# A change to a kernel

A Trainium2 kernel in raw Bass. Each change is traced through the code before it is run; then its result is given, and at the end why.

## The inputs

From the reference program:

~~~python
D_MODEL = 1024
BATCH = 1
SEQ = 1024
DEPTH = 2
CHUNK = 64
N_META = 16
N_A_LAYERS = DEPTH // 2
N_B_LAYERS = DEPTH - N_A_LAYERS
GDN_HEADS = 8
GDN_HEAD_DIM = 128
GDN_WIDTH = GDN_HEADS * GDN_HEAD_DIM
CONV_WIDTH = 4
SB_HEADS = 16
SB_HEAD_DIM = 64
SB_WIDTH = SB_HEADS * SB_HEAD_DIM
SB_BLOCK = 128
D_FF = -(-(8 * D_MODEL) // (3 * 256)) * 256
GDN_IN_COLS = 4 * GDN_WIDTH + 2 * GDN_HEADS
EPS = 1e-6
kernel_name = "yoco_gdn_stickbreaking_hybrid"
_drawn_inputs = setup_inputs
def setup_inputs(seed: int = 0) -> dict:
    key = jax.random.key(seed)
    ks = jax.random.split(key, 20)
    f32 = jnp.float32
    dense = lambda k, shape, fan_in: jax.random.normal(k, shape, f32) * (fan_in ** -0.5)
    gain = lambda k, shape: 1.0 + 0.02 * jax.random.normal(k, shape, f32)
    dt = jnp.exp(jax.random.uniform(ks[5], (N_A_LAYERS, GDN_HEADS), f32, math.log(1e-3), math.log(1e-1)))
    return {
        "x": jax.random.normal(ks[0], (BATCH, SEQ, D_MODEL), f32),
        "meta_tokens": jax.random.normal(ks[1], (N_META, D_MODEL), f32),
        "gdn_norm_g": gain(ks[2], (N_A_LAYERS, D_MODEL)),
        "gdn_w_in": dense(ks[3], (N_A_LAYERS, D_MODEL, GDN_IN_COLS), D_MODEL),
        "gdn_conv_w": dense(ks[4], (N_A_LAYERS, CONV_WIDTH, 3 * GDN_WIDTH), CONV_WIDTH),
        "gdn_a_log": jnp.log(jax.random.uniform(ks[6], (N_A_LAYERS, GDN_HEADS), f32, 1.0, 16.0)),
        "gdn_dt_bias": dt + jnp.log(-jnp.expm1(-dt)),
        "gdn_onorm_g": gain(ks[7], (N_A_LAYERS, GDN_HEAD_DIM)),
        "gdn_w_out": dense(ks[8], (N_A_LAYERS, GDN_WIDTH, D_MODEL), GDN_WIDTH),
        "kv_norm_g": gain(ks[9], (D_MODEL,)),
        "w_kv": dense(ks[10], (D_MODEL, 2 * SB_WIDTH), D_MODEL),
        "sb_norm_g": gain(ks[11], (N_B_LAYERS, D_MODEL)),
        "sb_w_q": dense(ks[12], (N_B_LAYERS, D_MODEL, SB_WIDTH), D_MODEL),
        "sb_w_o": dense(ks[13], (N_B_LAYERS, SB_WIDTH, D_MODEL), SB_WIDTH),
        "ffn_norm_g": gain(ks[14], (DEPTH, D_MODEL)),
        "ffn_w_gate_up": dense(ks[15], (DEPTH, D_MODEL, 2 * D_FF), D_MODEL),
        "ffn_w_down": dense(ks[16], (DEPTH, D_FF, D_MODEL), D_FF),
        "final_norm_g": gain(ks[17], (D_MODEL,)),
    }
def setup_inputs(seed=0):
    import zlib
    import numpy as np
    out = dict(_drawn_inputs(seed))
    spreads = {}
    factors = {'gdn_onorm_g': 4.438,
     'kv_norm_g': 5.395,
     'sb_norm_g': 8.0,
     'ffn_norm_g': 3.021,
     'final_norm_g': 2.872}
    for name, (base, spread) in spreads.items():
        noise = np.random.default_rng([zlib.crc32(name.encode()), seed]).standard_normal(out[name].shape)
        drawn = base * np.exp(spread * noise) if base else spread * noise
        out[name] = __import__('jax').numpy.asarray(drawn.astype(out[name].dtype))
    for name, factor in factors.items():
        out[name] = (out[name] * factor).astype(out[name].dtype)
    return out
~~~

## The kernel

This version passes the check below. Parts that the changes do not touch are left out, as marked.

~~~python
import concourse.bass as bass
from concourse import mybir
from contextlib import ExitStack
F32 = mybir.dt.float32
F32R = mybir.dt.float32r
BF16 = mybir.dt.bfloat16
ALU = mybir.AluOpType
ACT = mybir.ActivationFunctionType
D = 1024
KT = D // 128
SEQ = 1024
META = 16
L = SEQ + META
# ... lines 14 to 21 left out
BELOW = [(2, 4, 26, 2), (4, 8, 13, 4), (8, 16, 6, 8), (16, 32, 3, 16), (32, 40, 2, 32)]
# ... lines 23 to 27 left out
PAIRS = 8
ALL_CH = [(0, 348), (348, 346), (694, 346)]
SEQ_CH = [(META, 512), (META + 512, 512)]
# ... lines 31 to 33 left out
    def __init__(self, jobs, ring, chunks, prev, mm_jobs=None):
        self.jobs, self.ring, self.chunks, self.nch = jobs, ring, chunks, len(chunks)
# ... lines 36 to 41 left out
P_IN = Phase(32, 4, ALL_CH, None)
P_GO = Phase(8, 4, ALL_CH, P_IN)
P_F0 = Phase(6 * FG, 6, ALL_CH, P_GO, 4 * FG)
P_KV = Phase(16, 4, ALL_CH, P_F0)
P_Q = Phase(8, 4, SEQ_CH, P_KV)
P_O = Phase(8, 4, SEQ_CH, P_Q)
P_F1 = Phase(6 * FG, 6, SEQ_CH, P_O, 4 * FG)
TAKEN0 = {P_IN: 6, P_GO: 102, P_KV: 126, P_Q: 174, P_O: 190}
# ... lines 50 to 56 left out
UNITS = [(h, i) for big in (7, 6, 5, 4) for h in range(2) for i in (big, 7 - big)]
NU = len(UNITS)
# ... lines 59 to 76 left out
TURN_NO = turn_numbers()
def last_turn(U):
    return TURN_NO["P", U, len(TURNS[UNITS[U % NU][1]]) - 1]
def z_place(U):
    u = U % NU
    n = META + 128 * (UNITS[u][1] + 1)
    return (0 if u % 2 == 0 else 2048 - max(n, 512)), n
def down_banks(nch):
    return list(range(2 * nch, 8)) + list(range(nch, 2 * nch))
def trunk(nc, x, meta_tokens, gdn_norm_g, gdn_w_in, gdn_conv_w, gdn_a_log, gdn_dt_bias, gdn_onorm_g,
          gdn_w_out, kv_norm_g, w_kv, sb_norm_g, sb_w_q, sb_w_o, ffn_norm_g, ffn_w_gate_up,
# ... lines 88 to 96 stand in the diff
    w_kvv = w_kv.rearrange("(k p) n -> p k n", p=128)
    w_q = sb_w_q[0].rearrange("(k p) n -> p k n", p=128)
    w_o = sb_w_o[0].rearrange("(k p) n -> p k n", p=128)
    w_gu = [ffn_w_gate_up[i].rearrange("(k p) n -> p k n", p=128) for i in range(2)]
    w_dn = [ffn_w_down[i].rearrange("(t p) n -> t p n", p=128) for i in range(2)]
    ctx = ExitStack()
    with ctx:
        def sem(name):
            return ctx.enter_context(nc.semaphore(name))
        def keep(name, shape, dt=F32):
            return ctx.enter_context(nc.sbuf_tensor(name, shape, dt))
# ... lines 108 to 115 left out
        with ExitStack() as a:
            def over_x(name, shape, dt=F32):
                return a.enter_context(nc.sbuf_tensor(name, shape, dt))
# ... lines 119 to 123 left out
            with ExitStack() as b:
                b.enter_context(nc.sbuf_tensor("xpad", [128, KT, L], F32))
                obuf = b.enter_context(nc.sbuf_tensor("obuf", [128, 2, L], F32))
# ... lines 127 to 139 left out
            gact = over_x("gact", [128, L])
            aact = over_x("aact", [128, L])
            AH = over_x("AH", [128, 2, L], F32R)
            AL = over_x("AL", [128, 2, L], F32R)
            with ExitStack() as b:
                sqb = b.enter_context(nc.sbuf_tensor("sqb", [128, 2, KT, 348], F32))
            with ExitStack() as b:
                gB = b.enter_context(nc.sbuf_tensor("gB", [128, D], F32))
                fo = b.enter_context(nc.sbuf_tensor("fo", [128, 4, D], F32))
                fsq = b.enter_context(nc.sbuf_tensor("fsq", [128, 8], F32))
        with ExitStack() as a:
# ... lines 151 to 171 stand in the diff
            Xqk = head_only("Xqk", [128, 16, C])
            Xv = head_only("Xv", [128, 8, C])
            gBc = head_only("gBc", [128, 8, C])
# ... lines 175 to 178 left out
            onx = head_only("onx", [128, KT, L])
        XH = keep("XH", [128, KT, L], F32R)
        XL = keep("XL", [128, KT, L], F32R)
        with ExitStack() as a:
# ... lines 183 to 185 left out
        with ExitStack() as a:
            def gdn_const(name, shape, dt=F32):
                return a.enter_context(nc.sbuf_tensor(name, shape, dt))
# ... lines 189 to 194 left out
            wabH = gdn_const("wabH", [128, KT, 16], F32R)
            wabL = gdn_const("wabL", [128, KT, 16], F32R)
        with ExitStack() as a:
# ... lines 198 to 212 stand in the diff
            att("tpad", [128, 288])
            set_o = key_query("o")
            dvT1 = att("dvT1", [128, L])
            dV12 = [att(f"dV{i}", [128, 9, 256]) for i in range(2)]
            PB[1] = att("PB1", [128, 1152])
            Psm[1] = att("PS1", [128, 640])
            PTb[1] = att("PTb1", [128, 1056])
            PTs = [att(f"PTs{i}", [128, 544]) for i in range(2)]
        gpad = keep("gpad", [128, 2 * L + 512])
        with ExitStack() as a:
            def core(name, shape, dt=F32):
                return a.enter_context(nc.sbuf_tensor(name, shape, dt))
# ... lines 225 to 227 left out
            NT, Kde, V, U, attn, Qd, Kd = ([None, None] for _ in range(7))
# ... lines 229 to 262 left out
        raw_in = [sem(f"raw_in{s}") for s in range(6)]
        w_gain, w_hi, w_lo, mm_chunk, taken, d_mm, d_add = (sem(n) for n in (
            "w_gain", "w_hi", "w_lo", "mm_chunk", "taken", "d_mm", "d_add"))
        y_hi, y_lo, sq_r, acc_r, ss_r, ssln, r_r = (sem(n) for n in (
            "y_hi", "y_lo", "sq_r", "acc_r", "ss_r", "ssln", "r_r"))
        c_dt = sem("c_dt")
        x_in = [sem(f"x_in{i}") for i in range(3)]
        p_in, cst, cst2, x_tr, x_cpa, x_cpv, p_cp = (sem(n) for n in (
            "p_in", "cst", "cst2", "x_tr", "x_cpa", "x_cpv", "p_cp"))
        ab_in, ab_h, ab_l, ab_mm, ab_cp, sml = (sem(n) for n in (
            "ab_in", "ab_h", "ab_l", "ab_mm", "ab_cp", "sml"))
        conv = sem("conv")
        ob = sem("ob")
        stored = [sem("stored0"), sem("stored1")]
        gate_r, silu_g, gate_2, act_a, act_h, act_l = (sem(n) for n in (
            "gate_r", "silu_g", "gate_2", "act_a", "act_h", "act_l"))
        o_out = [sem(f"o_out{i}") for i in range(4)]
# ... lines 280 to 286 left out
        for n in ("ss kk tr x xu ft ks up op sp oss rn eg dec vt xc mh ml oc orn dm kn nt att u kd r us snew on "
                  "sq m0 lt qk sm2").split():
            cs[n] = [sem(f"c_{n}{g}") for g in range(2)]
        c_load, c_loadv, c_gb, c_gs, c_gate, c_s0, x_hi, x_lo = (sem(n) for n in (
# ... lines 291 to 301 left out
                return t[..., 0:96].rearrange(("p (m w) -> p m w" if len(t.shape) == 2 else "p h (m w) -> p h m w"), w=32)[..., 0:3:2, :]
            return t[..., 0:2 * b * count].rearrange(("p (m w) -> p m w" if len(t.shape) == 2 else "p h (m w) -> p h m w"),
                                                     w=2 * b)[..., 0:b]
# ... lines 305 to 316 stand in the diff
            return dV12[j % 2] if j else dV0
        def P_of(U):
            return (PB, Psm)[U % 2][U // 2 % 2]
# ... lines 320 to 325 left out
        def weights_of(ph, j):
            w = {P_GO: w_go, P_KV: w_kvv, P_Q: w_q, P_O: w_o}[ph]
# ... lines 328 to 330 left out
        TILES = [(0, META, 8)] + [(META + 128 * t, 128, t) for t in range(8)]
# ... lines 332 to 338 left out
        def _(sp):
# ... lines 340 to 349 left out
            sp.dma_start(xin[0:META, 8, :], meta_tokens).then_inc(x_in[0], 16)
# ... lines 351 to 358 left out
            sp.dma_start(alog[:, :], gdn_a_log[0:1, :].broadcast_to([C, 8])).then_inc(c_dt, 16)
            sp.dma_start(dtb[:, :], gdn_dt_bias[0:1, :].broadcast_to([C, 8])).then_inc(c_dt, 16)
            for j in range(4, 4 * GH):
# ... lines 362 to 366 left out
                if j == 30:
                    for b in range(2):
                        sp.wait_ge(stored[b], 8 * QKV)
# ... lines 370 to 372 left out
                    sp.dma_start(gBc[:, :, :], s_g[0:1].broadcast_to([128, 8, C])).then_inc(c_gb, 16)
            for b in range(2):
                sp.wait_ge(stored[b], 16 * 16)
# ... lines 376 to 381 left out
            for c in range(1, NC):
# ... lines 383 to 390 left out
                for g in range(2):
                    sp.wait_ge(cs["tr"][g], c)
# ... lines 393 to 396 left out
            for g in range(2):
                sp.wait_ge(cs["up"][g], NC - 1)
                sp.wait_ge(cs["r"][g], NC - 1)
                sp.wait_ge(cs["att"][g], NC)
# ... lines 401 to 408 left out
            def gate_up(ph, layer, s, col):
                sp.dma_start(slot3(raw[s]), w_gu[layer][:, :, ds(col, 128)]).then_inc(raw_in[s], 16)
            def down_rows(layer, s, row):
                sp.dma_start(raw[s][:, :], w_dn[layer][ds(row, 1)].rearrange("a p n -> p (a n)")).then_inc(raw_in[s], 16)
            def ffn(ph, layer, before):
                nch, DU = ph.nch, 8 * ph.nch
                d0 = 24 * FG * layer
                for s, col in ((0, 0), (1, FF), (2, 128), (3, FF + 128)):
                    sp.wait_ge(mm_chunk, before.mm0 + before.nch * (before.jobs - 3 + s))
# ... lines 418 to 442 left out
            for l in range(4, P_GO.jobs):
# ... lines 444 to 447 left out
            weight(P_KV, 0)
            for l in range(1, 4):
                sp.wait_ge(mm_chunk, P_KV.mm0 - 3 * (3 - l))
                weight(P_KV, l)
            plain(P_KV, 4)
            for l in range(4):
# ... lines 454 to 483 stand in the diff
                weight(P_O, l)
            plain(P_O, 4)
            ffn(P_F1, 1, P_O)
            sp.dma_start(gB[:, :], final_norm_g.rearrange("(a n) -> a n", a=1).broadcast_to([128, D])).then_inc(c_dt, 16)
            for t in range(QB):
                sp.wait_ge(x_cpv, 9 + t + 1)
                sp.dma_start(out[0, t * 128:(t + 1) * 128, :], fo[:, t % 4, :]).then_inc(o_out[t % 4], 16)
# ... lines 491 to 497 stand in the diff
            pool.memset(ident[:, :], 0.0).then_inc(cst, 1)
            pool.memset(negm[:, :], 0.0).then_inc(cst, 1)
# ... lines 500 to 535 left out
            for i, (t0, n, _) in enumerate(TILES):
# ... lines 537 to 540 left out
                pool.tensor_tensor(sqx[:, i % 2, :, 0:n], hT[:, :, t0:t0 + n], hT[:, :, t0:t0 + n], ALU.mult).then_inc(sq_r, 1)
            def squares(h, g):
# ... lines 543 to 546 left out
                pool.tensor_tensor(sq[g][:, :, :].rearrange("p w (h j) -> p w h j", h=HG), src, src,
                                   ALU.mult).then_inc(cs["sq"][g], 1)
            for j, (h, s) in enumerate(IN_JOBS):
                pool.wait_ge(ob, j + 1)
                pool.dma_start(s_in_w[h + s * 8:h + s * 8 + 1].rearrange("t p c j -> p (t c) j"),
                               obuf[:, j % 2, :].rearrange("p (c j) -> p c j", j=C)).then_inc(stored[j % 2], 16)
# ... lines 553 to 562 left out
            def mask(c, k, g):
# ... lines 564 to 568 left out
                if v < 5:
                    n = WIDTH[v]
                    lt = by_head(LT[g][:, 256 * v:256 * v + 256])[:, :, 0:n]
                    _, _, count, width = BELOW[v]
# ... lines 573 to 584 left out
            def decayed(h, g, w):
# ... lines 586 to 590 left out
                pool.tensor_tensor(by_head(dst[:, :]), KQ[g][:, :, w, :], by_head(EG[g][:, :]), ALU.mult).then_inc(cs["qk"][g], 1)
            def fade(t, g):
# ... lines 593 to 598 left out
                pool.tensor_tensor(by_head(S[g][:, :]), by_head(S[g][:, :]),
                                   egl[:, t % 3, HG * g:HG * g + HG].unsqueeze(2).broadcast_to([128, HG, 128]),
                                   ALU.mult).then_inc(cs["sm2"][g], 1)
            for c in range(-1, NC):
                levels, t, h = c >= 0, c - 1, c + 1
                head = h < NC
# ... lines 605 to 640 left out
            def ffn(ph, layer):
# ... lines 642 to 644 left out
                with pool.Fori(0, FG) as g:
                    for t in range(2):
                        for ch, (t0, n) in enumerate(chs):
                            o = slice(t0 - t00, t0 - t00 + n)
                            pool.wait_ge(silu_g, g * (2 * nch) + (a0 + nch * t + ch + 1))
                            pool.tensor_tensor(gact[:, o], gact[:, o], rs[:, t0:t0 + n], ALU.mult).then_inc(gate_2, 1)
            accumulate(P_GO)
            ffn(P_F0, 0)
            for ch, (t0, n) in enumerate(ALL_CH):
# ... lines 654 to 692 stand in the diff
                pool.memset(PTs[h][:, 512:544], 0.0).then_inc(t_zero, 1)
# ... lines 694 to 713 stand in the diff
        def _(act):
            def hi(s, count):
                act.wait_ge(raw_in[s], count)
                act.activation(WH[s][:, :], raw[s][:, :], ACT.Copy).then_inc(w_hi, 1)
            def hi_scaled(s, count):
                act.wait_ge(w_gain, count)
                act.activation(WH[s][:, :], raw[s][:, :], ACT.Copy).then_inc(w_hi, 1)
            def rsqrt(dst, sums, i):
                act.wait_ge(ss_r, i + 1)
                act.activation(dst, sums, ACT.Ln, bias=epsc[:, 0:1], scale=1.0 / D).then_inc(ssln, 1)
# ... lines 724 to 727 left out
            for i, (t0, n, _) in enumerate(TILES):
                act.wait_ge(x_tr, 2 * i + 3)
                act.activation(hT[:, 0:4, t0:t0 + n], PS[:, 2 * (i % 3), :].rearrange("p (k n) -> p k n", k=4)[:, :, 0:n],
                               ACT.Copy).then_inc(x_cpa, 1)
                act.wait_ge(x_cpa, i + 1)
                act.wait_ge(x_cpv, i + 1)
                act.activation(YH[:, :, t0:t0 + n], hT[:, :, t0:t0 + n], ACT.Copy).then_inc(y_hi, 1)
                if i:
                    u0, un, _ = TILES[i - 1]
# ... lines 737 to 743 left out
            act.activation(wabH[:, :, :], wab[:, :, :], ACT.Copy).then_inc(ab_h, 1)
            hi_scaled(2, 3)
            hi_scaled(3, 4)
            def in_job(j):
# ... lines 748 to 750 left out
                else:
                    act.wait_ge(taken, TAKEN0[P_IN] + 3 * (j + 1))
                if j > 1:
                    act.wait_ge(stored[b], 16 * (j // 2))
                act.activation(obuf[:, b, :], cac[:, :], ACT.Silu).then_inc(ob, 1)
                if j + 4 < len(IN_JOBS):
                    hi_scaled(j % 4, j + 5)
            def norms(h, g):
# ... lines 759 to 762 left out
                act.activation(rr[:, :, :], PS[:, b0:b0 + 2, 0:GW], ACT.Ln, bias=epsc[:, 0:1]).then_inc(cs["rn"][g], 1)
# ... lines 764 to 773 left out
            act.activation(t80[1][:, :, :], t80[1][:, :, :], ACT.Ln, bias=epsc[0:C, 1:2]).then_inc(sml, 1)
# ... lines 775 to 816 left out
            def result(t, g):
                act.wait_ge(cs["op"][g], t + 1)
                if t:
                    act.wait_ge(cs["oss"][g], t)
                    act.wait_ge(cs["on"][g], 2 * t)
                act.activation(osq[g][:, :], PS[:, 4 + g + 2 * (t == NC - 1), 0:GW], ACT.Square).then_inc(cs["oc"][g], 1)
                act.activation(o[g][:, :], PS[:, 4 + g + 2 * (t == NC - 1), 0:GW], ACT.Copy).then_inc(cs["oc"][g], 1)
# ... lines 824 to 838 left out
            for c in range(-1, NC + 1):
                levels, t, h = 0 <= c < NC, c - 1, c + 1
                tail, head = 0 <= t, h < NC
# ... lines 842 to 881 left out
            def residual(ph, nxt):
# ... lines 883 to 885 left out
                for l in range(ph.jobs):
                    for ch, (t0, n) in enumerate(ph.chunks):
                        act.wait_ge(taken, TAKEN0[ph] + PLACE[ph][l, ch] + 1)
# ... lines 889 to 898 left out
            def ffn(ph, layer):
# ... lines 900 to 910 left out
                def high(g, t):
                    act.wait_ge(act_a, g * (2 * nch) + (a0 + nch * (t + 1)))
                    act.wait_ge(d_mm, g * DU + d0)
                    act.activation(AH[:, t, 0:W], aact[:, 0:W], ACT.Copy).then_inc(act_h, 1)
# ... lines 915 to 936 left out
            hi_scaled(1, 34)
            last_high(FG - 1, 1)
            act.preload_act_table_set(LOG_EXP)
            for ch, (t0, n) in enumerate(ALL_CH):
                act.wait_ge(d_add, 24 * (FG - 1) + 8 * (ch + 1))
                act.activation(YH[:, :, t0:t0 + n], hT[:, :, t0:t0 + n], ACT.Copy).then_inc(y_hi, 1)
# ... lines 943 to 945 left out
                if ch == 1:
                    hi_scaled(2, 35)
# ... lines 948 to 966 stand in the diff
                if U > 3:
                    act.wait_ge(t_tr, last_turn(U - 4) + 1)
                act.activation(P_of(U)[:, 0:n], PSf[:, z0:z0 + n], ACT.Sigmoid, scale=-0.125).then_inc(t_kp, 1)
            def take_turned(U, g):
                k0, nb = TURNS[UNITS[U % NU][1]][g]
                n = TURN_NO["P", U, g]
                act.wait_ge(t_tr, n + 1)
                if U > 3:
                    act.wait_ge(t_pv, U // 4 * 2 - 1 + U % 2)
                if n == last_turn(U):
                    act.wait_ge(t_zero, 6)
                    act.activation(PT_of(U)[0:META, tail_of(U):tail_of(U) + 32], PS[0:META, 4 + n % 2, 128 * nb + 96:128 * nb + 128], ACT.Copy)
                act.activation(PT_of(U)[:, 128 * k0:128 * (k0 + nb)], PS[:, 4 + n % 2, 0:128 * nb], ACT.Copy).then_inc(t_ca, 1)
            def take_values(j, g):
                k0, nb = V_PARTS[g]
                n = TURN_NO["V", j, g]
                rows = META if g == 2 else 128
                act.wait_ge(t_tr, n + 1)
                act.wait_ge(t_zero, 2 if j == 0 else 10)
                if j > 2:
                    act.wait_ge(t_pv, NU // 2 * (j - 1))
# ... lines 988 to 999 stand in the diff
                take_turned(unit, 0)
                if unit + 3 < PAIRS * NU:
                    kept(unit + 3)
                for g in range(1, parts):
                    take_turned(unit, g)
# ... lines 1005 to 1018 stand in the diff
            result(0)
            residual(P_O, P_F1)
            last_high = ffn(P_F1, 1)
            last_high(FG - 1, 1)
            act.preload_act_table_set(LOG_EXP)
            for t in range(QB):
# ... lines 1025 to 1030 left out
                act.activation(fsq[:, t:t + 1], fsq[:, t:t + 1], ACT.Ln, bias=epsc[:, 0:1], scale=1.0 / D).then_inc(ssln, 1)
# ... lines 1032 to 1034 left out
        def _(dve):
            def lo(s, count):
                dve.wait_ge(w_hi, count)
                dve.tensor_tensor(WL[s][:, :], raw[s][:, :], WH[s][:, :].bitcast(F32), ALU.subtract).then_inc(w_lo, 1)
            def gain(s, col, count):
                dve.wait_ge(raw_in[s], count)
                dve.tensor_tensor(slot3(raw[s]), slot3(raw[s]), pvec[:, col:col + KT].unsqueeze(2).broadcast_to([128, KT, 128]),
                                  ALU.mult).then_inc(w_gain, 1)
# ... lines 1043 to 1046 left out
            def low(i):
                t0, n, _ = TILES[i]
                dve.wait_ge(y_hi, i + 1)
                dve.tensor_tensor(YL[:, :, t0:t0 + n], hT[:, :, t0:t0 + n], YH[:, :, t0:t0 + n].bitcast(F32),
                                  ALU.subtract).then_inc(y_lo, 1)
# ... lines 1052 to 1065 left out
            dve.tensor_tensor(wab[:, :, :], wab[:, :, :], pvec[:, GN:GN + KT].unsqueeze(2).broadcast_to([128, KT, 16]),
                              ALU.mult).then_inc(ab_h, 1)
            lo(1, 2)
            dve.wait_ge(ab_h, 2)
            dve.tensor_tensor(wabL[:, :, :], wab[:, :, :], wabH[:, :, :].bitcast(F32), ALU.subtract).then_inc(ab_l, 1)
# ... lines 1071 to 1074 left out
            for ch, (t0, n) in enumerate(ALL_CH):
                dve.wait_ge(ab_mm, ch + 1)
                dve.wait_ge(r_r, 9)
                dve.tensor_tensor(abT[:, t0:t0 + n], PS[0:16, 3 + ch, 0:n], rsA[0:16, t0:t0 + n], ALU.mult).then_inc(ab_cp, 1)
# ... lines 1079 to 1106 left out
            def unit(h, g):
# ... lines 1108 to 1218 left out
                dve.tensor_tensor(o[g][:, :], o[g][:, :], ro[g][:, :], ALU.mult).then_inc(cs["on"][g], 1)
# ... lines 1220 to 1228 left out
            for c in range(-1, NC + 1):
                levels, t, h = 0 <= c < NC, c - 1, c + 1
                tail, head = 0 <= t, h < NC
# ... lines 1232 to 1313 left out
            def ffn(ph, layer):
# ... lines 1315 to 1327 left out
                def up(g, t):
# ... lines 1329 to 1337 left out
                    dve.tensor_tensor(AL[:, t, 0:W], aact[:, 0:W], AH[:, t, 0:W].bitcast(F32), ALU.subtract).then_inc(act_l, 1)
# ... lines 1339 to 1386 left out
            def result(t):
                z = PS[:, :, :].rearrange("p b n -> p (b n)")[:, 512 * OUT_BANK[t]:512 * OUT_BANK[t] + D]
                if t == 0:
                    dve.wait_ge(c_dt, 48)
                dve.wait_ge(r_r, R_END + t + 1)
                dve.scalar_tensor_tensor(fo[:, t % 4, :], z, fsq[:, t:t + 1], gB[:, :], ALU.mult, ALU.mult).then_inc(x_cpv, 1)
# ... lines 1393 to 1397 left out
                    dve.tensor_tensor(sqb[:, b, 0:w, 0:n], sqb[:, b, 0:w, 0:n], sqb[:, b, w:2 * w, 0:n], ALU.add).then_inc(acc_r, 1)
            def scan(U):
                n = z_place(U)[1]
# ... lines 1401 to 1406 stand in the diff
                squares(1)
                squares(2)
                for l in range(P_KV.jobs + P_Q.jobs):
                    ph, m, b = (P_KV, l, l % 2) if l < P_KV.jobs else (P_Q, l - P_KV.jobs, l % 2)
# ... lines 1411 to 1417 stand in the diff
                            dve.wait_ge(r_r, R0[P_F0] + ch + 1)
                        dve.wait_ge(mm_chunk, ph.mm0 + ph.nch * m + ch + 1)
# ... lines 1420 to 1425 stand in the diff
                        nx = l + 4
                        gain(nx % 4, KVN if nx < P_KV.jobs else SBN, 16 * (P_KV.slot0[nx % 4] + nx // 4 + 1))
# ... lines 1428 to 1430 left out
            def outputs(j, ch):
                dve.wait_ge(t_pv, NU // 2 * j + 8 - ch)
                if j:
                    dve.wait_ge(t_ol, j)
# ... lines 1435 to 1445 stand in the diff
                    lo(u // 2 - 4, P_O.job0 + u // 2 - 3)
            for ch in (1, 0):
                outputs(PAIRS - 1, ch)
                dve.wait_ge(t_oh, PAIRS + 1 - ch)
                cols = slice(META + 512 * ch, META + 512 * ch + 512)
                dve.tensor_tensor(XL[:, PAIRS - 1, cols], oT[:, 512 * ch:512 * ch + 512], XH[:, PAIRS - 1, cols].bitcast(F32),
                                  ALU.subtract).then_inc(t_ol, 1)
# ... lines 1453 to 1457 left out
        def _(pe):
# ... lines 1459 to 1677 left out
            for c in range(-1, NC + 1):
                levels, t, h = 0 <= c < NC, c - 1, c + 1
                tail, head = 0 <= t, h < NC
# ... lines 1681 to 1718 left out
            def residual(ph, nxt):
# ... lines 1720 to 1735 left out
                for ch, (t0, n) in enumerate(nxt.chunks):
                    pe.wait_ge(y_lo, Y0[ph] + 8 + ch)
                    pe.wait_ge(taken, TAKEN0[ph] + nch * (ph.jobs - 2) + ch + 1)
# ... lines 1739 to 1741 left out
                pe.wait_ge(taken, TAKEN0[ph] + nch * ph.jobs)
            def total(ph, ch):
                t0, n = ph.chunks[ch]
                pe.wait_ge(acc_r, ACC0[ph] + ph.nch * (ph.jobs - 2) + ch + 1)
# ... lines 1746 to 1748 left out
            def ffn(ph, layer):
# ... lines 1750 to 1794 left out
                with pe.Fori(0, FG - 1) as g:
                    body(g, False)
                body(FG - 1, True)
# ... lines 1798 to 1808 stand in the diff
                while c0 < n:
                    c1 = min(n, c0 + 512 - (z0 + c0) % 512)
                    m0 = max(c0, n - 128)
                    z = PSf[:, z0 + c0:z0 + c1]
                    pe.matmul(z, q, KL[h][:, c0:c1], start=True, stop=False)
                    m = pe.matmul(z, q, KH[h][:, c0:c1], start=False, stop=m0 >= c1)
                    if m0 < c1:
                        m = pe.matmul(PSf[:, z0 + m0:z0 + c1], identb[:, :], maskb[:, m0 - n + 128:c1 - n + 128],
                                      start=False, stop=True)
                    c0 = c1
                m.then_inc(t_z, 1)
# ... lines 1820 to 1826 stand in the diff
                    pe.wait_ge(taken, TAKEN0[P_Q] + 2 * (P_Q.jobs - 2))
                for k in range(nb):
                    rn = META if g == 2 else 128
                    m = pe.transpose(PS[0:rn, 4 + n % 2, 128 * k:128 * k + 128],
                                     dvT_of(j)[:, 128 * (k0 + k):128 * (k0 + k) + rn], ident[:, :])
                m.then_inc(t_tr, 1)
            def turn(U, g):
                i = UNITS[U % NU][1]
                k0, nb = TURNS[i][g]
                n = TURN_NO["P", U, g]
                if n < 5:
                    pe.wait_ge(taken, TAKEN0[P_Q] + 2 * P_Q.jobs - 4 + n)
                pe.wait_ge(t_ca, n - 1)
                pe.wait_ge(t_p, U + 1)
                P = P_of(U)
# ... lines 1842 to 1845 left out
                m.then_inc(t_tr, 1)
            def weigh(U):
                j, u = divmod(U, NU)
                i = UNITS[u][1]
                V, P, r0 = dV_of(j), (PT_of(U - 2), PT_of(U)), tail_of(U)
                bank, c0 = 6 + i // 4, 128 * (i % 4)
                pe.wait_ge(t_ca, last_turn(U) + 1)
                if u < 4 and j:
                    pe.wait_ge(t_ot, 4 * j - 2 + 2 * (u % 2))
# ... lines 1855 to 1861 left out
                m.then_inc(t_pv, 1)
# ... lines 1863 to 1950 left out
~~~

## The check

Each version is built for the chip and then run in the instruction-level simulator with its race detector on. The run must end, and the outputs must be finite and agree with the reference within bounds. A version can fail by a data race, a semaphore race, a deadlock, NaN or inf, wrong values, a read of memory that it has not written, or a refusal by the build. The simulator fills memory that was never written with NaN and refuses most reads of bytes that still belong to an earlier tile.

## Change 1, to the kernel above

~~~diff
--- before.py
+++ after.py
@@ -88,9 +88,12 @@
           ffn_w_down, final_norm_g, out):
     ds = bass.ds
     s_in = nc.dram_tensor("s_in", (NC, 128, 32 * C), F32).ap()
-    s_kv = nc.dram_tensor("s_kv", (16, 128, L), F32).ap()
+    s_kh = nc.dram_tensor("s_kh", (8, 128, L), F32).ap()
+    s_kl = nc.dram_tensor("s_kl", (8, 128, L), F32).ap()
+    s_dv = nc.dram_tensor("s_dv", (8, 128, L), F32).ap()
     s_g = nc.dram_tensor("s_g", (NC, 8, C), F32).ap()
-    s_q = nc.dram_tensor("s_q", (8, 128, SEQ), F32).ap()
+    s_qh = nc.dram_tensor("s_qh", (8, 128, SEQ), F32).ap()
+    s_ql = nc.dram_tensor("s_ql", (8, 128, SEQ), F32).ap()
     s_in_w = s_in.rearrange("c p (t j) -> t p c j", t=32)
     w_in = gdn_w_in[0].rearrange("(k p) n -> p k n", p=128)
     w_go = gdn_w_out[0].rearrange("(k p) n -> p k n", p=128)
@@ -151,21 +154,15 @@
             def att_x(name, shape, dt=F32):
                 return a.enter_context(nc.sbuf_tensor(name, shape, dt))
             dvT0 = att_x("dvT0", [128, L])
-            with ExitStack() as b:
-                kraw0 = [b.enter_context(nc.sbuf_tensor(f"krawp{i}", [128, L], F32)) for i in range(2)]
             KL0 = [att_x(f"KLp{i}", [128, L], F32R) for i in range(2)]
             KH0 = [att_x(f"KHp{i}", [128, L], F32R) for i in range(2)]
-            att_x("ppad", [128, L])
-            vT = att_x("vT", [128, L])
-            bias0 = att_x("bias0", [128, 2, 8])
-            qraw0 = att_x("qraw0", [128, SEQ])
+            partH = [att_x(f"partH{i}", [128, L], F32R) for i in range(2)]
+            partL = [att_x("partL0", [128, L], F32R), None]
             att_x("opad", [128, 2 * L])
             QS0 = [att_x(f"QSp{i}", [128, SEQ], F32R) for i in range(2)]
             att_x("qpad", [128, 32])
             dV0 = att_x("dVp", [128, 9, 256])
-            att_x("bpad", [128, 816])
-            bias1 = att_x("bias1", [128, 2, 8])
-            qraw1 = att_x("qraw1", [128, SEQ])
+            partL[1] = att_x("partL1", [128, L], F32R)
         with ExitStack() as a:
             def head_only(name, shape):
                 return a.enter_context(nc.sbuf_tensor(name, shape, F32))
@@ -198,15 +195,14 @@
             def att(name, shape, dt=F32):
                 return a.enter_context(nc.sbuf_tensor(name, shape, dt))
             def key_query(tag):
-                with ExitStack() as b:
-                    kr = [b.enter_context(nc.sbuf_tensor(f"kraw{tag}{i}", [128, L], F32)) for i in range(2)]
-                return (kr, [att(f"KL{tag}{i}", [128, L], F32R) for i in range(2)],
+                return ([att(f"KL{tag}{i}", [128, L], F32R) for i in range(2)],
                         [att(f"KH{tag}{i}", [128, L], F32R) for i in range(2)],
                         [att(f"QS{tag}{i}", [128, SEQ], F32R) for i in range(2)])
             oT = att("oT", [128, SEQ])
             att("rpad", [128, 16])
             PB = [att("PB0", [128, 1152]), None]
-            att("epad", [128, 400])
+            bias = att("bias", [128, PAIRS, 2, 8])
+            att("epad", [128, 400 - 16 * PAIRS])
             set_e = key_query("e")
             Psm = [att("PS0", [128, 640]), None]
             PTb = [att("PTb0", [128, 1056]), None]
@@ -305,12 +301,14 @@
         def split(t, v):
             return t.rearrange(("p (m w) -> p m w" if len(t.shape) == 2 else "p h (m w) -> p h m w"), w=BELOW[v][3])
         t_load = [sem("t_load0"), sem("t_load1")]
-        (t_vload, t_hi, t_lo, t_dv, t_zero, t_z, t_kp, t_p, t_tr, t_ca, t_pv, t_ot, t_oh, t_ol) = (
-            sem(f"t_{n}") for n in "vload hi lo dv zero z kp p tr ca pv ot oh ol".split())
+        (t_vload, t_hi, t_lo, t_zero, t_z, t_kp, t_p, t_tr, t_ca, t_pv, t_ot, t_oh, t_ol) = (
+            sem(f"t_{n}") for n in "vload hi lo zero z kp p tr ca pv ot oh ol".split())
         PSf = PS[:, :, :].rearrange("p b n -> p (b n)")
         def keys_of(j):
-            return (kraw0, KL0, KH0, QS0) if j == 0 else (set_o if j % 2 else set_e)
-        qraw, bias = [qraw0, qraw1], [bias0, bias1]
+            return (KL0, KH0, QS0) if j == 0 else (set_o if j % 2 else set_e)
+        PARTS = [2] * 8 + [1] * 8 + [2] * 8
+        def stored_by(l):
+            return 16 * (16 + sum(PARTS[l % 2:l + 1:2]))
         def dvT_of(j):
             return dvT1 if j else dvT0
         def dV_of(j):
@@ -454,30 +452,33 @@
                 sp.wait_ge(mm_chunk, P_Q.mm0 - 3 * (3 - l))
                 weight(P_Q, l)
             def load_pair(j):
+                KL, KH, QS = keys_of(j)
                 for b in range(2):
+                    head = slice(64 * b, 64 * b + 64)
                     for half in range(2):
                         rows = slice(64 * half, 64 * half + 64)
-                        sp.dma_start(keys_of(j)[0][b][rows, :], s_kv[j, 64 * b:64 * b + 64]).then_inc(t_load[b], 16)
-                        sp.dma_start(qraw[b][rows, :], s_q[j, 64 * b:64 * b + 64]).then_inc(t_load[b], 16)
+                        sp.dma_start(KL[b][rows, :].bitcast(F32), s_kl[j, head]).then_inc(t_load[b], 16)
+                        sp.dma_start(QS[b][rows, :].bitcast(F32), (s_qh, s_ql)[half][j, head]).then_inc(t_load[b], 16)
+                        sp.dma_start(KH[b][rows, :].bitcast(F32), s_kh[j, head]).then_inc(t_load[b], 16)
             def load_v(j):
-                sp.dma_start(vT[:, :], s_kv[8 + j]).then_inc(t_vload, 16)
+                sp.dma_start(dvT_of(j)[:, :], s_dv[j]).then_inc(t_vload, 16)
             for l in range(4, P_Q.jobs):
                 sp.wait_ge(mm_chunk, P_Q.mm0 + P_Q.nch * (l - 3))
                 weight(P_Q, l)
                 if l == 5:
-                    sp.wait_ge(stored[0], 16 * (16 + 9))
-                    sp.wait_ge(stored[1], 16 * (16 + 8))
+                    sp.wait_ge(stored[0], stored_by(16))
                     load_pair(0)
                     load_v(0)
             sp.wait_ge(mm_chunk, P_O.mm0)
-            for b in range(2):
-                sp.wait_ge(stored[b], 16 * 28)
             for j in range(1, PAIRS):
-                sp.wait_ge(t_dv, 4 * j)
+                sp.wait_ge(stored[j % 2], stored_by(16 + j))
+                if j > 1:
+                    sp.wait_ge(t_tr, TURN_NO["V", j - 1, 2] + 1)
                 load_v(j)
-                sp.wait_ge(t_lo, 4 * j)
                 if j > 1:
                     sp.wait_ge(t_z, NU * (j - 1))
+                for b in range(2):
+                    sp.wait_ge(t_load[b], 96 * j)
                 load_pair(j)
             sp.wait_ge(t_z, NU * (PAIRS - 1))
             for l in range(4):
@@ -491,7 +492,7 @@
             for b in range(4):
                 sp.wait_ge(o_out[b], 32)
             for b in range(2):
-                sp.wait_ge(stored[b], 16 * 28)
+                sp.wait_ge(stored[b], stored_by(22 + b))
         @block.gpsimd
         def _(pool):
             pool.memset(ones[:, :], 1.0).then_inc(cst, 1)
@@ -654,39 +655,19 @@
                 pool.wait_ge(y_hi, Y0[P_F0] + ch + 1)
                 pool.tensor_tensor(YL[:, :, t0:t0 + n], hT[:, :, t0:t0 + n], YH[:, :, t0:t0 + n].bitcast(F32),
                                    ALU.subtract).then_inc(y_lo, 1)
-            with pool.Fori(0, 4) as i:
-                for s in range(4):
-                    pool.wait_ge(taken, i * 12 + (TAKEN0[P_KV] + 3 * (s + 1)))
-                    pool.dma_start(s_kv[ds(i * 4 + s, 1)].rearrange("a p n -> p (a n)"), obuf[:, s % 2, :]).then_inc(stored[s % 2], 16)
-            def split_keys(j, b):
-                kr, KL, KH, QS = keys_of(j)
-                pool.wait_ge(t_hi, 4 * j + 2 * b + 2)
-                pool.tensor_tensor(KL[b][:, :], kr[b][:, :], KH[b][:, :].bitcast(F32), ALU.subtract).then_inc(t_lo, 1)
-                pool.wait_ge(t_lo, 4 * j + 2 * b + 1)
-                pool.tensor_tensor(QS[b][64:128, :], qraw[b][64:128, :], QS[b][64:128, :].bitcast(F32),
-                                   ALU.subtract).then_inc(t_lo, 1)
-                pool.wait_ge(t_lo, 4 * j + 2 * b + 2)
-            def value_steps(j):
-                d = dvT_of(j)
-                pool.wait_ge(t_vload, 16 * (j + 1))
-                if j > 1:
-                    pool.wait_ge(t_tr, TURN_NO["V", j - 1, 2] + 1)
-                    pool.wait_ge(t_ot, 4 * (j - 1))
-                pool.tensor_tensor(d[:, 1:L], vT[:, 0:L - 1], vT[:, 1:L], ALU.subtract).then_inc(t_dv, 1)
-                pool.tensor_scalar(d[:, 0:1], vT[:, 0:1], -1.0, None, ALU.mult).then_inc(t_dv, 1)
-                pool.tensor_copy(bias[j % 2][:, 0, :], vT[:, 0:SEQ].rearrange("p (i q) -> p i q", q=128)[:, :, 127]).then_inc(t_dv, 1)
-                pool.tensor_copy(bias[j % 2][:, 1, :], vT[:, META:L].rearrange("p (i q) -> p i q", q=128)[:, :, 127]).then_inc(t_dv, 1)
-            for m in range(P_Q.jobs):
-                pool.wait_ge(taken, TAKEN0[P_Q] + 2 * (m + 1))
-                pool.dma_start(s_q[m], obuf[:, m % 2, 0:SEQ]).then_inc(stored[m % 2], 16)
-                if m == 3:
+            def store(l):
+                m, b, n = l % 8, l % 2, L if l < 16 else SEQ
+                pool.wait_ge(t_lo, l + 1)
+                if l // 8 != 1:
+                    pool.dma_start((s_kh, None, s_qh)[l // 8][m], partH[b][:, 0:n].bitcast(F32)).then_inc(stored[b], 16)
+                    pool.dma_start((s_kl, None, s_ql)[l // 8][m], partL[b][:, 0:n].bitcast(F32)).then_inc(stored[b], 16)
+                else:
+                    pool.dma_start(s_dv[m], partL[b][:, :].bitcast(F32)).then_inc(stored[b], 16)
+            for l in range(23):
+                store(l)
+                if l == 19:
                     pool.memset(dV0[:, 0:8, 64:192], 0.0).then_inc(t_zero, 1)
                     pool.memset(dV0[:, 8, :], 0.0).then_inc(t_zero, 1)
-                    value_steps(0)
-                if m == 4:
-                    split_keys(0, 0)
-                if m == 5:
-                    split_keys(0, 1)
             pool.wait_ge(mm_chunk, P_O.mm0)
             for h in range(2):
                 pool.memset(PTb[h][:, 1024:1056], 0.0).then_inc(t_zero, 1)
@@ -694,20 +675,7 @@
             for d in dV12:
                 pool.memset(d[:, 0:8, 64:192], 0.0).then_inc(t_zero, 1)
                 pool.memset(d[:, 8, :], 0.0).then_inc(t_zero, 1)
-            for b in range(2):
-                pool.wait_ge(stored[b], 16 * 28)
-            def result(j):
-                pool.wait_ge(t_ot, 4 * (j + 1))
-                pool.tensor_copy(XH[:, j, META:L], oT[:, :]).then_inc(t_oh, 1)
-                pool.wait_ge(t_oh, j + 1)
-                pool.tensor_tensor(XL[:, j, META:L], oT[:, :], XH[:, j, META:L].bitcast(F32), ALU.subtract).then_inc(t_ol, 1)
-            for j in range(PAIRS):
-                if j:
-                    result(j - 1)
-                if j < PAIRS - 1:
-                    value_steps(j + 1)
-                    split_keys(j + 1, 0)
-                    split_keys(j + 1, 1)
+            store(23)
             accumulate(P_O)
             ffn(P_F1, 1)
         @block.scalar
@@ -948,19 +916,19 @@
                     hi_scaled(3, 36)
             for ch, (t0, n) in enumerate(ALL_CH):
                 rsqrt(rs[:, t0:t0 + n], PS[:, 6 + ch % 2, 0:n], R0[P_F0] + ch)
-            def split_keys(j, b):
-                kr, _, KH, QS = keys_of(j)
-                act.wait_ge(t_load[b], 64 * (j + 1))
-                if j:
-                    act.wait_ge(t_z, max(NU * (j - 1), 3))
-                act.activation(KH[b][:, :], kr[b][:, :], ACT.Copy).then_inc(t_hi, 1)
-                act.activation(QS[b][:, :], qraw[b][:, :], ACT.Copy).then_inc(t_hi, 1)
-            for l in range(4, P_KV.jobs + P_Q.jobs):
-                hi_scaled(l % 4, 32 + l + 1)
-                if l == 21:
-                    split_keys(0, 0)
-                if l == 22:
-                    split_keys(0, 1)
+            def high_part(l):
+                b, n = l % 2, L if l < 16 else SEQ
+                if l // 8 == 1:
+                    return
+                done = TAKEN0[P_KV] + 3 * (l + 1) if l < 16 else TAKEN0[P_Q] + 2 * (l - 15)
+                act.wait_ge(taken, done)
+                if l > 1:
+                    act.wait_ge(stored[b], stored_by(l - 2))
+                act.activation(partH[b][:, 0:n], obuf[:, b, 0:n], ACT.Copy).then_inc(t_hi, 1)
+            for l in range(23):
+                high_part(l)
+                if l < 20:
+                    hi_scaled(l % 4, 32 + l + 5)
             def kept(U):
                 z0, n = z_place(U)
                 act.wait_ge(t_z, U + 1)
@@ -988,12 +956,19 @@
                 act.activation(dV_of(j)[0:rows, k0:k0 + nb, :].rearrange("p k (q c) -> p k q c", c=64)[:, :, 0:4:3, :],
                                PS[0:rows, 4 + n % 2, 0:128 * nb].rearrange("p (k q c) -> p k q c", q=2, c=64),
                                ACT.Copy).then_inc(t_ca, 1)
+            def pair_result(j):
+                act.wait_ge(t_ot, 4 * (j + 1))
+                if j == 5:
+                    for b in range(2):
+                        act.wait_ge(stored[b], stored_by(22 + b))
+                act.activation(XH[:, j, META:L], oT[:, :], ACT.Copy).then_inc(t_oh, 1)
             kept(0)
             take_values(0, 0)
             take_values(0, 1)
             kept(1)
             take_values(0, 2)
             kept(2)
+            high_part(23)
             for unit in range(PAIRS * NU):
                 j, u = divmod(unit, NU)
                 parts = len(TURNS[UNITS[u][1]])
@@ -1005,14 +980,15 @@
                 if j < PAIRS - 1:
                     if u in V_SLOT:
                         take_values(j + 1, V_SLOT[u])
-                    if u in (3, 7):
-                        split_keys(j + 1, u // 4)
+                    if u == 4 and j:
+                        pair_result(j - 1)
+                elif u == 4:
+                    pair_result(j - 1)
                 elif u in (5, 7):
                     hi(u // 2 - 2, 16 * (P_O.slot0[u // 2 - 2] + 1))
             act.preload_act_table_set(LOG_EXP)
             def result(ch):
                 act.wait_ge(t_ot, 4 * PAIRS - 2 * ch)
-                act.wait_ge(t_lo, 4 * PAIRS)
                 act.activation(XH[:, PAIRS - 1, META + 512 * ch:META + 512 * ch + 512], oT[:, 512 * ch:512 * ch + 512],
                                ACT.Copy).then_inc(t_oh, 1)
             result(1)
@@ -1401,6 +1377,21 @@
                 dve.wait_ge(t_kp, U + 1)
                 P = P_of(U)[:, 0:n][:, ::-1]
                 dve.tensor_tensor_scan(P, P, P, 1.0, ALU.mult, ALU.bypass).then_inc(t_p, 1)
+            def low_part(l):
+                m, b, n = l % 8, l % 2, L if l < 16 else SEQ
+                x = obuf[:, b, 0:n]
+                if l > 1:
+                    dve.wait_ge(stored[b], stored_by(l - 2))
+                if l // 8 == 1:
+                    dve.wait_ge(taken, TAKEN0[P_KV] + 3 * (l + 1))
+                    d = partL[b][:, :].bitcast(F32)
+                    dve.tensor_tensor(d[:, 1:L], x[:, 0:L - 1], x[:, 1:L], ALU.subtract)
+                    dve.tensor_scalar(d[:, 0:1], x[:, 0:1], -1.0, None, ALU.mult)
+                    dve.tensor_copy(bias[:, m, 0, :], x[:, 0:SEQ].rearrange("p (i q) -> p i q", q=128)[:, :, 127])
+                    dve.tensor_copy(bias[:, m, 1, :], x[:, META:L].rearrange("p (i q) -> p i q", q=128)[:, :, 127]).then_inc(t_lo, 1)
+                else:
+                    dve.wait_ge(t_hi, l + 1 if l < 8 else l - 7)
+                    dve.tensor_tensor(partL[b][:, 0:n], x, partH[b][:, 0:n].bitcast(F32), ALU.subtract).then_inc(t_lo, 1)
             def project():
                 lo(2, P_KV.job0 + 3)
                 gain(3, KVN, 16 * (P_KV.slot0[3] + 1))
@@ -1411,7 +1402,10 @@
                     if l == P_KV.jobs + P_Q.jobs - 1:
                         scan(0)
                         scan(1)
-                    dve.wait_ge(stored[b], 16 * ((32 + l) // 2))
+                    if l > 1:
+                        dve.wait_ge(t_lo, l - 1)
+                    else:
+                        dve.wait_ge(stored[b], 16 * 16)
                     for ch, (t0, n) in enumerate(ph.chunks):
                         o0 = t0 - ph.chunks[0][0]
                         if l == 0:
@@ -1420,6 +1414,8 @@
                         bank = ph.nch * b + ch if ph is P_KV else q_bank(m, ch)
                         dve.tensor_tensor(obuf[:, b, o0:o0 + n], PS[:, bank, 0:n], rs[:, t0:t0 + n],
                                           ALU.mult).then_inc(taken, 1)
+                    if l:
+                        low_part(l - 1)
                     if l + 3 < P_KV.jobs + P_Q.jobs:
                         lo((l + 3) % 4, P_KV.job0 + l + 4)
                     if l + 4 < P_KV.jobs + P_Q.jobs:
@@ -1435,11 +1431,18 @@
                 src = PS[:, 6 + ch, :].rearrange("p (i q) -> p i q", q=128)
                 dst = oT[:, 512 * ch:512 * ch + 512].rearrange("p (i q) -> p i q", q=128)
                 for w, (q0, q1) in enumerate(((0, 96), (96, 128))):
-                    v = bias[j % 2][:, w, 4 * ch:4 * ch + 4].unsqueeze(2).broadcast_to([128, 4, q1 - q0])
+                    v = bias[:, j, w, 4 * ch:4 * ch + 4].unsqueeze(2).broadcast_to([128, 4, q1 - q0])
                     dve.tensor_tensor(dst[:, :, q0:q1], src[:, :, q0:q1], v, ALU.add).then_inc(t_ot, 1)
+            def pair_result(j):
+                dve.wait_ge(t_oh, j + 1)
+                dve.tensor_tensor(XL[:, j, META:L], oT[:, :], XH[:, j, META:L].bitcast(F32), ALU.subtract).then_inc(t_ol, 1)
             for unit in range(2, PAIRS * NU):
                 j, u = divmod(unit, NU)
                 scan(unit)
+                if unit == 4:
+                    low_part(23)
+                if j and u == 7:
+                    pair_result(j - 1)
                 if j and u in (1, 2):
                     outputs(j - 1, 2 - u)
                 if j == PAIRS - 1 and u in (8, 10):
@@ -1798,11 +1801,11 @@
             def scores(U):
                 j, u = divmod(U, NU)
                 h, i = UNITS[u]
-                _, KL, KH, QS = keys_of(j)
+                KL, KH, QS = keys_of(j)
                 z0, n = z_place(U)
                 q = QS[h][:, 128 * i:128 * i + 128]
                 if u in (0, 2):
-                    pe.wait_ge(t_lo, 4 * j + u + 2)
+                    pe.wait_ge(t_load[u // 2], 96 * (j + 1))
                 if U > 1:
                     pe.wait_ge(t_kp, U - 1 if u else U)
                 c0 = 0
@@ -1820,7 +1823,7 @@
             def turn_values(j, g):
                 k0, nb = V_PARTS[g]
                 n = TURN_NO["V", j, g]
-                pe.wait_ge(t_dv, 4 * (j + 1))
+                pe.wait_ge(t_vload, 16 * (j + 1))
                 if n > 1:
                     pe.wait_ge(t_ca, n - 1)
                 else:
~~~

### Trace

1. Hunks in order.
 - DRAM: `s_kv`, `s_q` become `s_kh`, `s_kl`, `s_dv`, `s_qh`, `s_ql`.
 - `att_x` region: `kraw0`, `ppad`, `vT`, `bias0/1`, `qraw0/1` go; `partH`, `partL` come.
 - `att` region: `kraw` sets go; `bias` takes 128 words of `epad`.
 - Semaphores: `t_dv` goes; `PARTS` and `stored_by` appear.
 - SP: loads go straight into `KL`, `QS`, `KH`, `dvT`, 96 on `t_load[b]` per pair.
 - Pool: only `store(l)` and memsets remain.
 - ACT: `high_part`, `pair_result`.
 - DVE: `low_part`, `pair_result`.
 - PE: waits on `t_load` and `t_vload`.

2. Addresses in 4-byte words, relative to the `att_x` start. `dvT0` 0–1040, `KL0` to 3120, `KH0` to 5200, `partH` 5200–7280, `partL[0]` 7280–8320, `opad` 8320–10400, `QS0` and `qpad` to 12480, `dV0` to 14784, `partL[1]` to 15824. The old run ppad+vT+bias0+qraw0 was 1040+1040+16+1024 = 3120, the same as three parts, so `opad` still covers `obuf`. The old end was 16640, so nothing grows. In `att`, 1024+16+1152+128+272 = 2592, the old sum and the size of `gpad`; `set_e` does not move.

3. Does anything live sit under the parts at first write? `high_part(0)` waits for `TAKEN0[P_KV] + 3`, after all `r_r` of the phase and the first projection matmuls, hence after the first FFN's use of the overlays. `bias` is first written at l = 8. Which earlier tensor covered those `epad` words is in left-out lines, so nothing is charged there.

4. Store counts. For l = 0: 16*(16+2); l = 8: 4 key parts and one value, 16*25; l = 16: 8+4+2 = 14, 16*30; l = 22 or 23: 16*34. `store` issues two DMAs for keys and queries and one for values, matching `PARTS`. Can a later store fill an earlier count? `store(l)` needs `t_lo >= l+1`, and `low_part(l)` first waits `stored_by(l - 2)`; the same-parity DMAs are complete before the next are issued.

5. `obuf` reuse. At l = 2 DVE waits `t_lo >= 1`, so `low_part(0)` is done; that waited `t_hi >= 1`, so ACT's read is done. At l = 16, `t_lo >= 15` covers job 14. At l = 23, `t_lo >= 22` covers job 21. `t_hi` is l+1 for keys, then 16→9 and 23→16, since values give none. These agree.

6. Do the four value instructions with one increment leave a gap? The increment is on the last, and the Trainium skill gives VectorE a strict FIFO queue; the pieces are disjoint and none reads another's output. The same-engine reading of `obuf` is covered by the `taken` wait. `bias` is read by `outputs` only after later DVE waits on `t_lo`.

7. Projection cycle. DVE iteration l writes `obuf`, runs `low_part(l-1)`, then `lo` for job l+3. ACT has by then to run `high_part(l-1)` and `hi_scaled` of job l+3, whose gain DVE issued in iteration l-1. Middle trip l = 17: ACT needs gain of job 20, issued at 16. SP stops at `stored_by(16)` with weights up to Q job 5 issued, while `low_part(16)` runs at l = 17. No cycle.

8. Tail of the projection. At l = 23 DVE scans 0 and 1 before `low_part(22)`. ACT's `high_part(22)` needs `taken` of job 22, done in the previous trip, then comes `kept(0)`. `take_values(0, 0)` needs two zero fills, placed after `store(19)`, whose `low_part` ran at l = 20. `high_part(23)` follows `kept(2)`; `low_part(23)` at unit 4 meets `t_hi` 16. Pool fills `PTb` before `store(23)`, so ACT's `t_zero` 6 does not depend on that store.

9. Pair loads. Six DMAs per b give 96; PE waits `96 * (j + 1)`. `keys_of` alternates sets, and `load_pair(j)` waits `t_z >= 16*(j-1)`, so pair j-2 is finished with the set. The SP wait `t_load[b] >= 96*j` separates consecutive loads. Pair j's parts come from jobs j, 8+j, 16+j, all of parity j%2, so one `stored` wait covers them. Query halves are high then low, as before. Copies to or from F32R tensors use `.bitcast(F32)` on the SBUF side; the Trainium skill says a float32r destination casts and needs the Pool queue, which the bitcast avoids. High and low parts were already written as F32R by ACT and DVE.

10. `t_vload`. For j > 1, `load_v(j)` waits for the last V turn of j-1, which followed its own `t_vload`. For j = 1 there is only `mm_chunk >= P_O.mm0` and `stored`. Could `load_v(1)` increments meet PE's wait for 16? That is closed if PE takes the first value turn before its last query matmul. `turn_values` for n ≤ 1 waits only for query jobs through m = 5, and DVE scans U = 1 before taking query job 7, with ACT's `kept(1)` behind two value takes. This fits an early value turn, but PE's calling order is left out; it remains a doubt and not a finding.

11. Results. ACT `pair_result(j-1)` at u = 4 waits `t_ot >= 4*j`; DVE gives those at u = 1, 2. ACT has already issued `kept` of u = 7, so DVE reaches its `pair_result` at u = 7. The next `outputs` waits `t_ol`, which that step gives. At j = 7 the `elif` runs pair 6. Then `t_oh` is 7, and the last halves make 8 and 9, as DVE waits.

12. Overlays by results. By scope order `XH`, then `XL`, begin where `att_x` began: `XH[5]` is `partH[0]`, `XH[6]` `partH[1]`, `XH[7]` `partL[0]`, while `partL[1]` lies in `XL[6]` and `XL[7]`. Removed Pool waits on `stored` guarded the old DMAs from `obuf`; no DMA of this phase reads `obuf` now. The part DMAs are covered by ACT's wait on both `stored_by(22 + b)` at j == 5, which DVE inherits through `t_oh`. `XL[0]` over `obuf` comes at pair 1, unit 7, after `low_part(23)`.

13. Weighing. No certain fault was found. The riskiest new access is the result write over the staging parts, closed by `act.wait_ge(stored[b], stored_by(22 + b))`. The open points are the j = 1 `t_vload` increment and the unseen earlier owner of the `bias` words. The forecast is a pass.

Verdict before the run: it passes the check (chance of passing: 75 in 100).

### Result

The version passed the check.

## Why change 1 passed

A near version failed with a semaphore race:

~~~text
SemaphoreRace: PE (I-17442) waits for semaphore $229 t_load0 >= 192, which can be met by SP (I-452) (incremented it to 112), SP (I-453) (incremented it to 128), SP (I-454) (incremented it to 144), SP (I-455) (incremented it to 160), SP (I-456) (incremented it to 176), SP (I-457) (incremented it to 192) and also by SP (I-453) (incremented it to 128), SP (I-454) (incremented it to 144), SP (I-455) (incremented it to 160), SP (I-456) (incremented it to 176), SP (I-457) (incremented it to 192), SP (I-468) (incremented it to 208): on hardware the wait may pass after either.
~~~

From that version to this one:

~~~diff
--- before.py
+++ after.py
@@ -478,4 +478,6 @@
                 if j > 1:
                     sp.wait_ge(t_z, NU * (j - 1))
+                for b in range(2):
+                    sp.wait_ge(t_load[b], 96 * j)
                 load_pair(j)
             sp.wait_ge(t_z, NU * (PAIRS - 1))
~~~

`scores` waits `pe.wait_ge(t_load[u // 2], 96 * (j + 1))`, and all pairs share one `t_load[b]`: six DMAs of 16 per pair. The easiest break is pair j's increments completing a count meant for pair j-1.

`sp.wait_ge(t_z, NU * (j - 1))` does not exclude that. For j = 2 it asks only 16 score steps, which is pair 0, so pair 1's loads may still be in flight.

The near version lacked only `for b in range(2): sp.wait_ge(t_load[b], 96 * j)`. Its message shows that gap: PE's wait for 192 belongs to pair 1. I-452 to I-457 raise the count from 96 to 192. I-468, likely the first `t_load0` DMA of pair 2, can replace one of them and allows 208.

With the added lines, SP issues `load_pair(2)` only once both counters stand at 192, so only pair 1's own increments can meet PE's wait; the same holds at each j.

The rule comes from the message, a wait that different increments can meet. The Trainium skill agrees: with two DMAs in flight on one semaphore, a wait can pass before the first has fully landed. The simulator pass does not settle the chip.

The trace in hindsight. The forecast was right. Step 9 decided it: "The SP wait `t_load[b] >= 96*j` separates consecutive loads" is the line the near version lacked, though step 13 ranked another access as riskiest.

Step 4 is false twice. "l = 22 or 23: 16*34" should be 16*36: eight keys parts, four values parts and eight queries parts of one parity make 20, plus 16. "4 key parts and one value" should be eight key parts, from four jobs with `PARTS` 2; the total 16*25 stands. The code computes both with `stored_by`, so the verdict is unaffected.

Step 10 left PE's calling order open, and step 3 the earlier owner of the `bias` words, both on left-out lines. The pass settles both for the simulator only.

To carry over. When loads move onto a per-buffer semaphore that successive rounds share, check that each round's DMAs are issued only after the previous round's full count; a wait that frees the buffer need not show that the preceding loads have landed.
